# A change to a kernel

A Trainium2 kernel in raw Bass. Each change is traced through the code before it is run; then its result is given, and at the end why.

## The inputs

From the reference program:

~~~python
D_MODEL = 1024
BATCH = 1
SEQ = 256
DEPTH = 2
CHUNK = 64
Q_BLOCK = 128
HEAD_DIM = 64
H_SPARSE = 8
H_FOX = 8
H_IDX = 8
D_IDX = 64
TOPK_MAX = 256
ROPE_THETA = 500000.0
ROT_DIM = HEAD_DIM // 4
ROT_DIM_IDX = D_IDX // 4
D_FF = 2816
CONV_W = 3
N_BRANCH = 2
EPS = 1e-6
NEG_INF = -1e30
W_SPARSE = H_SPARSE * HEAD_DIM
W_FOX = H_FOX * HEAD_DIM
IN_SPLITS = (W_SPARSE, HEAD_DIM, HEAD_DIM, H_IDX * D_IDX, D_IDX, H_IDX,
             W_FOX, W_FOX, W_FOX, H_FOX, N_BRANCH * D_MODEL)
N_IN = W_SPARSE + 2 * HEAD_DIM + H_IDX * D_IDX + D_IDX + H_IDX + 3 * W_FOX + H_FOX + N_BRANCH * D_MODEL
N_BRANCH_2 = 5
BRANCH_W = D_MODEL // 4
HG_HEADS = 4
HG_DK = BRANCH_W // HG_HEADS
HG_CHUNK = 64
CONF_K = 31
SC_K = 3
AT_HEADS = 4
AT_KV_HEADS = 2
AT_HD = BRANCH_W // AT_HEADS
AT_BLOCK = 128
AT_WINDOW = 128
REL_BUCKETS = 32
REL_MAX_DIST = 128
MEM_LEN = 256
MEM_HEADS = 4
MEM_HD = BRANCH_W // MEM_HEADS
IN_WIDTH = sum(IN_COLS)
F32 = jnp.float32
_drawn_inputs = setup_inputs
def setup_inputs(seed=0):
    out = dict(first_inputs(seed))
    for name, value in second_inputs(seed + 1).items():
        if name != "x":
            out[name + "_2"] = value
    return out
def setup_inputs(seed=0):
    import zlib
    import numpy as np
    out = dict(_drawn_inputs(seed))
    spreads = {}
    factors = {'conf_dw_b_2': 10.362,
     'conf_ln_b_2': 18.98,
     'attn_sink_2': 39.475,
     'mem_norm_2': 8.0,
     'hg_lb_logits_2': 7.636,
     'hg_onorm_2': 4.532,
     'conf_ln_g_2': 7.125,
     'rel_bias_2': 4.856}
    for name, (base, spread) in spreads.items():
        noise = np.random.default_rng([zlib.crc32(name.encode()), seed]).standard_normal(out[name].shape)
        drawn = base * np.exp(spread * noise) if base else spread * noise
        out[name] = jnp.asarray(drawn.astype(out[name].dtype))
    for name, factor in factors.items():
        out[name] = (out[name] * factor).astype(out[name].dtype)
    return out
~~~

## The kernel

This version passes the check below. Parts that the changes do not touch are left out, as marked.

~~~python
from contextlib import ExitStack
import numpy as np
import concourse.bass as bass
from concourse import mybir
F32 = mybir.dt.float32
F32R = mybir.dt.float32r
I32 = mybir.dt.int32
U8 = mybir.dt.uint8
ACT = mybir.ActivationFunctionType
ALU = mybir.AluOpType
AX_X = mybir.AxisListType.X
P = 128
S = 256
D = 1024
KD = D // P
NT = S // P
L1 = 2
L2 = 2
EPS = 1e-6
# ... lines 20 to 35 left out
RING = 5
SPLIT = 6
BANKS = 7
SUB = 8
POOL_EVERY = 2
POOL_KT = 1
# ... lines 42 to 47 left out
class Step:
    def __init__(self, kind, subs, first, l=None, t=None, j=None, i=None, k=None, n=None, v=None, W=None,
                 H=None, q=None, a=None, hs=None, g=None, e=None, ps=None, psb=None, what=None, name=None,
                 src=None, after=None, prev=None, mode=None, hn=None, which=None, chunk=None, part=None,
                 eng=None, nv=None, np_=None, atts=None, pair=None, grp=None, turned=None, hp=None, slot=None,
# ... lines 53 to 55 left out
        self.kind, self.subs, self.first, self.upto = kind, subs, first, None
        self.l, self.t, self.j, self.i, self.k, self.n, self.v = l, t, j, i, k, n, v
        self.W, self.H, self.q, self.a, self.hs, self.g, self.e = W, H, q, a, hs, g, e
        self.ps, self.psb, self.what, self.name, self.src, self.after, self.prev = ps, psb, what, name, src, after, prev
        self.mode, self.hn, self.which, self.chunk, self.part, self.eng, self.nv = mode, hn, which, chunk, part, eng, nv
        self.np_, self.atts, self.pair, self.grp, self.turned, self.hp, self.slot = np_, atts, pair, grp, turned, hp, slot
        self.values, self.norms, self.tp, self.pvs, self.base, self.br, self.other = values, norms, tp, pvs, base, br, other
        self.scale, self.lag, self.dir, self.prevn, self.k0, self.k1, self.ys = scale, lag, dir, prevn, k0, k1, ys
        self.gate, self.sc_taken, self.last_ready = gate, sc_taken, last_ready
class Plan:
    def __init__(self):
        self.steps, self.chunks, self.blocks = [], [], []
# ... lines 68 to 71 left out
        self.counts = {}
    def count(self, name, by=1):
        was = self.counts.get(name, 0)
        self.counts[name] = was + by
        return was
# ... lines 77 to 102 left out
    def add(self, kind, subs=(), **more):
        st = Step(kind, list(subs), self.first, **more)
        if st.subs:
            for b, _ in st.subs:
                self.block_last[b] = st.last_ready
            b, o = st.subs[-1]
            self.first = b + 1 if o == SUB - 1 else b
        self.steps.append(st)
        return st
def tile_cols(name, lead, pieces, rows=D, row0=0):
    return [(name, lead, row0 + k * P, pieces) for k in range(rows // P)]
def plan():
    p = Plan()
    def fm(kind, tile, **more):
        b = p.full_bank()
        return p.add(kind, subs=tile, ps=b, last_ready=b.ready, **more)
    def plain(name, lead, c0, n, rows=D):
# ... lines 120 to 128 stand in the diff
    queue = []
    def reduce_mod():
        if state["summed"]:
            l, g, nv, np_ = state["summed"]
            state.update(summed=None, red=p.full_bank())
            p.add("modred", ps=state["red"], psb=p.full_bank(), l=l, g=g, nv=nv, np_=np_)
            state["red"] = p.steps[-1].psb
    def some_mod(n=1):
        reduce_mod()
        for _ in range(min(n, len(queue))):
            l, g, part = queue.pop(0)
            mod(l, g, part, "dve")
    def att(name, l, t, H, W, slot, after, values):
        a = p.count("att")
        hs = p.count("att_heads", H)
        prev = state.get(("L", slot))
# ... lines 145 to 149 left out
        return dict(name=name, l=l, t=t, H=H, W=W, slot=slot, a=a, hs=hs, values=values)
    def att_out(c, mid=None):
        mid = list(mid or [])
        H = c["H"]
# ... lines 154 to 178 left out
    def stats(after, src, tiles=None):
        i = p.count("norm")
        for k in range(KD + 1):
            if tiles and k < KD:
                after.append(tiles(k))
            if k:
# ... lines 185 to 204 stand in the diff
        def pair(kind, tiles, **more):
            us = []
            for t in range(NT):
                b = p.full_bank()
                st = p.add(kind, subs=tiles[0] + tiles[1] if t == NT - 1 else [], ps=b, last_ready=b.ready,
                           t=t, pair=tiles[0][0][0], l=l, n=2, **more)
# ... lines 211 to 230 left out
        def idx(t):
# ... lines 232 to 285 left out
        for j in range(KF):
# ... lines 287 to 289 left out
            last_up = p.add("up", prev=last_up if j else None, subs=t[0] + t[1], last_ready=b.ready, ps=a, psb=b, j=j, l=l, n=p.count("up"))
            if j % 4 == 2 and queue and queue[0][0] == l:
                some_mod()
        p.add("upend", l=l, prev=last_up)
        while queue and queue[0][0] == l:
            some_mod()
        reduce_mod()
# ... lines 297 to 303 stand in the diff
                return early[j]
            ps = fm("dn", dn[j], j=j, l=l).ps
            some_mod()
            return ps
        x_stats = stats([], "x", down)
        reduce_mod()
    plan2(p, fm, plain, norm, stats, att, att_out, att_turn, x_stats)
    return p
def plan2(p, fm, plain, norm, stats, att, att_out, att_turn, x_stats):
# ... lines 313 to 316 left out
    def token_tiles(tiles, n, **more):
        us = []
        for t in range(NT):
            b = p.full_bank()
            p.add("tm", subs=[s for x in tiles for s in x] if t == NT - 1 else [], ps=b, last_ready=b.ready, t=t,
                  pair=tiles[0][0][0], n=n, q=0, **more)
            us.append(b)
        return us
# ... lines 325 to 334 stand in the diff
    kv_taken[1] += token_tiles(v1, 2, what="mv", l=1, src="mem")
    state = dict(z=None, lag=False, br=[None] * 4, brn=[0] * 4)
    hgo = [None]
    def z(name, l, proj, after, scale):
        for j in range(2):
            b = p.full_bank()
            n = p.count("z")
# ... lines 342 to 370 left out
    for l in range(L2):
# ... lines 372 to 421 left out
            def add():
                st = p.add("hgs", l=l, v=v, e=[p.full_bank() for _ in range(2)], after=[])
                sc_taken.extend(st.e)
# ... lines 425 to 465 left out
        norm("z", None, "z", stats([], "z", lambda j: fm("wo2", wo[j], j=j, l=l, i=p.counts["norm"] - 1).ps), l=l)
        x_after = [("xz", l * KD + k + 1) for k in range(KD)]
def schedule():
    p = plan()
    for b in range(1, len(p.blocks)):
        if p.block_last[b] is None:
            p.block_last[b] = p.block_last[b - 1]
# ... lines 473 to 479 stand in the diff
                order.append(p.block_chunk[n])
# ... lines 481 to 486 stand in the diff
    for st in p.steps:
        if st.kind == "mod":
            st.chunk = place[st.chunk]
# ... lines 490 to 529 left out
CO, N_CO = const_layout()
# ... lines 531 to 568 left out
def lay_out(a):
# ... lines 570 to 572 left out
    for c, (kind, what) in enumerate(p.chunks):
        if kind == "mod":
            l, g, part = what
# ... lines 576 to 627 left out
class Chain:
    def __init__(self, engine, sem):
        self.engine, self.sem, self.n = engine, sem, 0
    def inc(self, ins):
        self.n += 1
        return ins.then_inc(self.sem, 1)
    def wait(self):
        self.engine.wait_ge(self.sem, self.n)
HI_ORDER = (0, 1, 2, 3, 7, 4, 5, 6)
KV = KD - POOL_KT
def program(nc, weights, small, const, levels, buckets, far, x_t, mem_t, pos, scratch, out):
    p = schedule()
    ctx = ExitStack()
    with ctx:
        def sb(name, shape, dt=F32):
            return ctx.enter_context(nc.sbuf_tensor(name, shape, dt))
        def sem(name):
            return ctx.enter_context(nc.semaphore(name))
        ring = [sb(f"ring{i}", [P, 2 * SUB * P]) for i in range(RING)]
# ... lines 647 to 651 left out
        hb = sb("h_val", [P, KD, S])
        modacc = sb("modacc", [P, 4, 256])
# ... lines 654 to 658 left out
        gp = sb("gain", [P, L1, 2, KD])
        mean2 = sb("mean2", [P, S])
        rpow = sb("rpow", [P, S])
        rsq = sb("rsq", [P, S])
        rinv_t = sb("rinv_t", [P, S])
        trig = sb("trig", [P, 2, NT, 8])
        stats8 = sb("stats8", [P, 6, 2, 8])
        tiny = sb("tiny", [P, 4])
        lbv = sb("lbv", [P, 8, 4])
        nsink = sb("nsink", [P, L2, 4])
# ... lines 669 to 723 left out
        rsqm = place("rsq_mem", [P, S], 57344)
# ... lines 725 to 745 left out
        ang = place("ang", [P, 6, NT, 8], 58112)
# ... lines 747 to 749 left out
        sums = ctx.enter_context(nc.psum_tensor("sums", [P, 512], F32))
        loaded = [sem(f"chunk_loaded{i}") for i in range(RING)]
        small_in = sem("small_in")
        setup_in = sem("setup_in")
        rel_ready = sem("rel_ready")
        x_in = sem("x_in")
        w_hi = sem("w_hi_done")
# ... lines 757 to 762 stand in the diff
        vec = sem("vector_order")
        sca = sem("scalar_order")
        gps = sem("gpsimd_order")
        sq_done = sem("squares_done")
        sq_sum = sem("squares_summed")
        sums_ready = sem("sums_ready")
        mean_ready = sem("mean_ready")
        ln_done = sem("ln_done")
        guess_done = sem("guess_done")
        rsq_ready = sem("rsq_ready")
        hval_v = sem("h_val_by_vector")
# ... lines 774 to 778 left out
        angle = sem("angle_ready")
        trig_done = sem("trig_done")
# ... lines 781 to 806 left out
        lb_diff = sem("lb_diff_ready")
        lb_exp = sem("lb_exp_done")
# ... lines 809 to 838 left out
        def ss(name, i=0, n=1):
            return sm[:, SM[name][0] + i:SM[name][0] + i + n]
        ident, ones, one2 = cc("ident"), co[:, CO["one"][0]:CO["one"][0] + P], cc("one")
# ... lines 842 to 848 left out
        def wait_loaded(engine, c):
            engine.wait_ge(loaded[c % RING], 16 * (c // RING + 1))
# ... lines 851 to 854 left out
        def heads_q(st):
# ... lines 856 to 861 left out
            if st.name == "mem":
                return (lambda h: mqT[half(h), h // 2, t * P:t * P + P], lambda h: mkT[half(h), st.l, h // 2, :],
                        lambda k, h: mv[:, st.l, k, h * DH:h * DH + DH])
            if st.name == "win":
                return (lambda h: aqT[half(h), h // 2, t * P:t * P + P], lambda h: akT[half(h), h // 2, :],
# ... lines 867 to 872 stand in the diff
                return
            if st.k == 1 and st.i:
                engine.wait_ge(rsq_ready, st.i)
            if st.k > 1:
                engine.wait_ge(sq_sum, (KD - 1) * st.i + st.k - 1)
            engine.tensor_tensor(mean2[:], hb[:, 0, :] if st.k == 1 else mean2[:], hb[:, st.k, :],
                                 ALU.add).then_inc(sq_sum, 1)
# ... lines 880 to 918 left out
        def _(pe):
# ... lines 920 to 924 left out
            def wait_h(hn, k):
                if k < KV:
                    pe.wait_ge(h_lo_v, hn * KV + k + 1)
                else:
                    pe.wait_ge(h_lo_p, hn * POOL_KT + k - KV + 1)
            def linear(to, subs, hi, lo, first=0, made=None, count=0):
                new = fresh.pop(hi.name, None)
                for i, (b, o) in enumerate(subs):
                    if new is not None:
                        wait_h(new, i)
                    if made is not None:
                        pe.wait_ge(made, count + i + 1)
# ... lines 937 to 958 left out
                last.then_inc(ready, 1)
            def setup(st):
# ... lines 961 to 969 stand in the diff
                    pe.wait_ge(o_norm, st.atts)
                pe.wait_ge(sq_sum, (KD - 1) * (st.i + 1))
                pe.matmul(sums[:, 0:S], ones, mean2[:], start=True, stop=True).then_inc(sums_ready, 1)
            def norm(st):
                if st.hn is not None:
                    fresh[output_of(st)[1].name] = st.hn
            def modred(st):
                for i, u in enumerate((st.ps, st.psb)):
                    to = claim(u)
                    if i == 0:
# ... lines 980 to 987 stand in the diff
                to = claim(st.ps)
                pe.wait_ge(rope_done, 2 * st.l + st.grp + 1)
# ... lines 990 to 995 left out
            def cum(st):
# ... lines 997 to 1001 left out
            def idx(st):
# ... lines 1003 to 1067 left out
            def dn(st):
# ... lines 1069 to 1073 left out
            def tm(st):
# ... lines 1075 to 1087 left out
            def lnsum(st):
                to = claim(st.ps)
                pe.wait_ge(ln_sq if st.i else conf_conv, st.l + 1)
                src = ctmp if st.i else cc_
# ... lines 1092 to 1124 left out
            def hgn(st):
                to = claim(st.ps)
                pe.wait_ge(hg_sq, st.l + 1)
                pe.matmul(to[:], blocks64, hb[:, 2:4, :].rearrange("p g s -> p (g s)"), start=True,
# ... lines 1129 to 1135 stand in the diff
            for st in p.steps:
                if st.kind in do:
                    do[st.kind](st)
        @block.scalar
        def _(act):
            split = [0]
            def split_to(n):
                while split[0] <= n:
# ... lines 1144 to 1146 left out
                        act.wait_ge(ready, p.block_last[b - SPLIT])
                        if b - SPLIT in p.padding:
                            act.wait_ge(*lo_of(b - SPLIT))
# ... lines 1150 to 1159 stand in the diff
                if st.src == "z":
                    return
                if st.i == 0 and st.k == 0:
                    act.wait_ge(small_in, 32)
                if st.k == 0 and st.hn:
                    act.wait_ge(h_lo_v, st.hn * KV)
                if st.k == KV and st.hn:
                    act.wait_ge(h_lo_p, st.hn * POOL_KT)
                if st.after is None:
                    act.wait_ge(x_in if st.src == "x" else mem_in, 16)
                elif isinstance(st.after, tuple):
                    act.wait_ge(x_norm if st.after[0] == "xn" else x_z, st.after[1])
# ... lines 1172 to 1184 stand in the diff
                        if k < KV:
                            act.wait_ge(hval_v, st.hn * KV + k + 1)
                        else:
                            act.wait_ge(hval_p, st.hn * POOL_KT + k - KV + 1)
                        shift = gain(k)[1]
                        if k < KV and shift is not None:
                            act.activation(hi[:, k, :], v[:, k, :], ACT.Identity, bias=shift).then_inc(h_hi, 1)
                        else:
                            act.activation(hi[:, k, :], v[:, k, :], ACT.Copy).then_inc(h_hi, 1)
            def tm(st):
# ... lines 1195 to 1197 left out
                if st.what in ("qi", "qa"):
                    h = 4 * st.q + (10 if st.what == "qa" else 0)
                    m = act.activation(R[:, t, h:h + 4, :], f[:, 0:256].rearrange("p (h d) -> p h d", d=DH), ACT.Copy,
                                       scale=0.125 if st.what == "qa" else 1.0)
# ... lines 1202 to 1213 left out
            def decay(st):
                act.wait_ge(f_abs, st.l + 1)
                act.activation(fln[:], fab[:], ACT.Exp, scale=-1.0).then_inc(f_exp, 1)
                act.wait_ge(f_exp, st.l + 1)
                act.activation(fln[:], fln[:], ACT.Ln, bias=1.0).then_inc(f_log, 1)
            def idx(st):
# ... lines 1220 to 1222 left out
                act.activation(relu[:, st.n % 2, :].rearrange("p (e w) -> p e w", e=2)[:, :, 0:st.W],
                               bank[st.ps.bank][:].rearrange("p (e w) -> p e w", e=2)[:, :, 0:st.W], ACT.Relu,
                               scale=0.125).then_inc(taken[st.ps.bank], 1)
            def tr(st):
# ... lines 1227 to 1231 left out
            def qkf(st):
                wait_ready(act, st.ps)
                to = qf if st.what == "q" else kf
                act.activation(to[:, st.j, :], bank[st.ps.bank][:, 0:S], ACT.Copy,
                               scale=0.125 if st.what == "q" else 1.0).then_inc(taken[st.ps.bank], 1)
            def gate1(st):
# ... lines 1238 to 1240 left out
                act.activation(sig[:, st.j, :], bank[st.ps.bank][:, 0:S], ACT.Tanh,
                               scale=0.5).then_inc(taken[st.ps.bank], 1)
# ... lines 1243 to 1261 left out
            def ot(st):
# ... lines 1263 to 1269 left out
                act.activation(OH[:, st.base:st.base + n, st.t * P:st.t * P + P],
                               bank[st.ps.bank][:, 0:n * P].rearrange("p (j q) -> p j q", q=P),
                               ACT.Copy).then_inc(o_hi, 1)
            def y1(st):
                if st.br:
                    act.wait_ge(y_sum, st.n + 1)
                    act.activation(MH[:, st.j, :], ysum[:, 4 + st.j % 2, :], ACT.Copy, scale=0.5).then_inc(m_hi, 1)
            def up_tanh(prev):
                wait_taken(act, prev.ps)
                j = prev.j
                act.activation(th[:, j % 3, :], up_a[:, j % 3, :], ACT.Tanh, scale=0.5).then_inc(tanh_done, 1)
            def up_hi(l, j):
                n = l * KF + j
                act.wait_ge(glu, n + 1)
                act.activation(AH[:, j, :], av[:, j % 3, :], ACT.Copy).then_inc(a_hi, 1)
            def up(st):
                for u, to, c in ((st.ps, up_a, st.j), (st.psb, up_b, KF + st.j)):
                    wait_ready(act, u)
                    act.activation(to[:, st.j % 3, :], bank[u.bank][:, 0:S], ACT.Identity,
                                   scale=ss(("conv_w", st.l, 2), c), bias=ss(("conv_b", st.l), c)).then_inc(tap, 1)
# ... lines 1290 to 1300 left out
            def load_bias(st):
                if st.after is not None:
                    wait_ready(act, st.after)
                else:
                    act.wait_ge(x_norm, KD)
# ... lines 1306 to 1314 stand in the diff
                to = {"mk": mkT[:, st.l, j, :], "mq": mqT[:, j, :], "aq": aqT[:, j, :], "ak": akT[:, j, :],
                      "sb": sbv[:, j, :], "sc": ctmp[:, j, :], "ca": cc_[:, j, :], "hq": hq[:, j, :]}[st.what]
                act.activation(to, bank[st.ps.bank][:, 0:S], ACT.Copy,
                               scale=0.125 if st.what in ("mq", "aq") else 1.0).then_inc(taken[st.ps.bank], 1)
            def cb(st):
                wait_ready(act, st.ps)
                act.activation(ctmp[:, st.j, :], bank[st.ps.bank][:, 0:S], ACT.Tanh, scale=0.5).then_inc(
                    taken[st.ps.bank], 1)
            def hf(st):
                wait_ready(act, st.ps)
                act.activation(EX[:, st.dir, st.j, :], bank[st.ps.bank][:, 0:S], ACT.Exp,
                               scale=-1.0).then_inc(taken[st.ps.bank], 1)
            def z_hi(prev):
                act.wait_ge(y_val, prev.n + 1)
                act.activation(YH[:, prev.slot, :], yv[:, prev.n % 2, :], ACT.Copy).then_inc(y_hi, 1)
            def z(st):
                wait_ready(act, st.ps)
                act.activation(thz[:, st.n % 2, :], bank[st.ps.bank][:, 0:S], ACT.Tanh, scale=0.5).then_inc(z_tanh, 1)
# ... lines 1333 to 1336 left out
            def gate2(st):
# ... lines 1338 to 1340 left out
                act.activation(sig2[:, st.j % 4, :], bank[st.ps.bank][:, 0:S], ACT.Tanh,
                               scale=0.5).then_inc(taken[st.ps.bank], 1)
            def m2_high(l, j):
                act.wait_ge(macc_done, (l * GATED + GATED - 1) * KD + j + 1)
                act.activation(YH[:, j, :], macc[:, j, :], ACT.Copy, scale=0.5).then_inc(m2_hi, 1)
# ... lines 1346 to 1350 left out
            def wo2(st):
# ... lines 1352 to 1355 left out
                act.activation(hb[:, st.j, :], f, ACT.Square).then_inc(sq_done, 1)
                act.activation(macc[:, st.j, :], f, ACT.Copy, scale=ss(("npost", st.l), st.j)).then_inc(
                    taken[st.ps.bank], 1)
            def lnsum(st):
# ... lines 1360 to 1362 left out
                else:
                    act.activation(rpow[:], mean2[:], ACT.Ln).then_inc(ln_log, 1)
                    act.wait_ge(ln_log, st.l + 1)
                    act.activation(rpow[:], rpow[:], ACT.Exp, scale=-0.5).then_inc(ln_guess, 1)
            def lnend(st):
                act.wait_ge(ln_n, st.l + 1)
                act.activation(ctmp[:], cc_[:], ACT.Tanh, scale=0.5).then_inc(ln_tanh, 1)
            def hgscan(st):
                act.wait_ge(f_ready, st.l + 1)
                act.activation(EX[:], EX[:], ACT.Ln).then_inc(f_ln, 1)
            def hgd(st):
                act.wait_ge(e_diff, st.n + 1)
                act.activation(EX[:], EX[:], ACT.Exp).then_inc(e_done, 1)
            def hgo(st):
                wait_taken(act, st.ps)
                act.activation(hb[:, 2:4, :], hb[:, 0:2, :], ACT.Square).then_inc(hg_sq, 1)
            def hgn(st):
                wait_taken(act, st.ps)
# ... lines 1381 to 1387 stand in the diff
            for st in p.steps:
                split_to(st.upto)
                if st.kind in do:
                    do[st.kind](st)
        @block.vector
        def _(ve):
            own = Chain(ve, vec)
            split = [0]
            def split_to(n):
                while split[0] <= n:
                    b = split[0]
                    if b % POOL_EVERY != POOL_EVERY - 1:
                        ve.wait_ge(w_hi, b + 1)
                        ve.tensor_tensor(WL[:, b % SPLIT], ring_half(b), WH[:, b % SPLIT].bitcast(F32),
                                         ALU.subtract).then_inc(w_lo_v, 1)
                    split[0] += 1
            def tt(o, a, b, op):
# ... lines 1405 to 1410 stand in the diff
                for h in range(4):
                    m = ve.tensor_copy(relr[:, h, :], sm[0:BUCKETS, SM["rel"][0] + h:SM["rel"][0] + h + 1]
# ... lines 1413 to 1420 left out
                own.wait()
# ... lines 1422 to 1429 left out
                for i in range(2):
                    step(ve.scalar_tensor_tensor(ang[:, 4 + i], ang[:, 2 + i], -c1, ang[:, 0], ALU.mult, ALU.add))
                    step(ve.scalar_tensor_tensor(ang[:, 4 + i], ang[:, 2 + i], -c2, ang[:, 4 + i], ALU.mult, ALU.add))
                    step(ve.scalar_tensor_tensor(ang[:, 4 + i], ang[:, 2 + i], -c3, ang[:, 4 + i], ALU.mult, ALU.add))
                step(ve.tensor_scalar(ang[:, 5], ang[:, 5], float(np.pi / 2), None, ALU.add))
                ve.tensor_scalar(ang[:, 4:6], ang[:, 4:6], 3.141592, -3.141592, ALU.min, ALU.max).then_inc(angle, 1)
                for h, u in enumerate(st.e):
                    wait_ready(ve, u)
                    tt(line[:, h, :], bank[u.bank][:], fart[:], ALU.add).then_inc(taken[u.bank], 1)
# ... lines 1439 to 1444 stand in the diff
                w = ring[st.chunk % RING][:].rearrange("p (k c) -> p k c", c=256)
# ... lines 1446 to 1454 stand in the diff
                    if k < KD - 1:
                        step(m)
                m.then_inc(mod_v, 1)
            def modred(st):
# ... lines 1459 to 1463 left out
                wait_taken(ve, st.psb)
                step(tt(modv[:, st.l, st.g, :], modsum[:], ss(("mod_b", st.l, st.g), 0, KD), ALU.add))
# ... lines 1466 to 1486 stand in the diff
                        if shift is None:
                            tt(lo[:, k, :], v[:, k, :], hi[:, k, :].bitcast(F32), ALU.subtract).then_inc(h_lo_v, 1)
                        else:
                            ve.scalar_tensor_tensor(lo[:, k, :], v[:, k, :], shift, hi[:, k, :].bitcast(F32), ALU.add,
                                                    ALU.subtract).then_inc(h_lo_v, 1)
                    for k in range(KV + 3):
                        if k < KV:
                            ve.scalar_tensor_tensor(v[:, k, :], src[:, k, :], gain(k)[0], rs[:], ALU.mult,
                                                    ALU.mult).then_inc(hval_v, 1)
                        if k >= 3:
                            part(k - 3)
                if st.mode == "final":
                    for k in range(KD):
                        ve.scalar_tensor_tensor(x[:, k, :], x[:, k, :], ss("final_g", k), rsq[:], ALU.mult,
                                                ALU.mult).then_inc(x_norm, 1)
                elif st.mode == "z":
                    for k in range(KD + 2):
                        if k < KD:
                            own.inc(tt(macc[:, k, :], macc[:, k, :], rsq[:], ALU.mult))
                        if k >= 2:
# ... lines 1507 to 1513 stand in the diff
                    wait_taken(ve, u)
                if st.l == 0 and st.grp == 0:
                    ve.wait_ge(trig_done, 1)
                hs = slice(10 * st.grp, 10 * st.grp + 10)
                def tab(i, t):
                    return trig[:, i, t:t + 1, :].broadcast_to([P, 10, 8])
# ... lines 1520 to 1525 left out
                own.wait()
# ... lines 1527 to 1532 left out
            def decay(st):
# ... lines 1534 to 1539 left out
            def cum(st):
                ve.wait_ge(f_log, st.l + 1)
                own.inc(ve.scalar_tensor_tensor(lf16[:, :, 0:8], fx[:], 0.0, fln[:], ALU.min, ALU.subtract))
                ve.scalar_tensor_tensor(lf16[:, :, 8:16], fx[:], 0.0, fln[:], ALU.min,
                                        ALU.subtract).then_inc(decay_ready, 1)
            def decay2(st):
# ... lines 1546 to 1559 left out
            def idx(st):
                wait_taken(ve, st.ps)
                for e, h in enumerate(pair_heads(st.hp)):
                    src = relu[:, st.n % 2, e * S:e * S + st.W]
# ... lines 1564 to 1674 left out
            def dn(st):
# ... lines 1676 to 1684 left out
            def up_lo(l, j):
                ve.wait_ge(a_hi, l * KF + j + 1)
                tt(AL[:, j, :], av[:, j % 3, :], AH[:, j, :].bitcast(F32), ALU.subtract).then_inc(a_lo, 1)
# ... lines 1688 to 1698 left out
                if st.j >= 3:
                    up_lo(st.l, st.j - 3)
            def upend(st):
# ... lines 1702 to 1727 stand in the diff
                    wait_taken(ve, u)
                if st.j == 0:
# ... lines 1730 to 1733 left out
            def sconv(st):
                own.wait()
                for u in st.after:
                    wait_taken(ve, u)
                for k in range(SC_K):
# ... lines 1739 to 1745 left out
                    own.wait()
                step(tt(sbv[:], sbv[:], ctmp[:], ALU.mult))
            def cb(st):
# ... lines 1749 to 1755 left out
            def cconv(st):
# ... lines 1757 to 1771 left out
            def lnsum(st):
# ... lines 1773 to 1789 left out
            def lnend(st):
# ... lines 1791 to 1801 left out
            def hgf(st):
# ... lines 1803 to 1882 left out
            def z(st):
# ... lines 1884 to 1887 left out
                src = {"mem": ypre["mem"], "at": ypre["at"], "sc": sbv, "cf": cc_, "hg": hb}[st.name][:, st.j, :]
# ... lines 1889 to 1896 left out
            def m2_low(l, j):
                ve.wait_ge(m2_hi, l * KD + j + 1)
                ve.scalar_tensor_tensor(YL[:, j, :], macc[:, j, :], 0.5, YH[:, j, :].bitcast(F32), ALU.mult,
                                        ALU.subtract).then_inc(m2_lo, 1)
            def br(st):
# ... lines 1902 to 1910 left out
                else:
                    ve.scalar_tensor_tensor(g, g, 1.0, f, ALU.add, ALU.mult).then_inc(taken[st.ps.bank], 1)
                    if st.i == GATED - 1 and st.j:
                        m2_low(st.l, st.j - 1)
                    wait_taken(ve, st.ps)
# ... lines 1916 to 1924 stand in the diff
                if st.kind in do:
                    do[st.kind](st)
        @block.gpsimd
        def _(po):
            own = Chain(po, gps)
            split = [0]
            def split_to(n):
                while split[0] <= n:
                    b = split[0]
                    if b % POOL_EVERY == POOL_EVERY - 1:
                        po.wait_ge(w_hi, b + 1)
                        po.tensor_tensor(WL[:, b % SPLIT], ring_half(b), WH[:, b % SPLIT].bitcast(F32),
                                         ALU.subtract).then_inc(w_lo_p, 1)
                    split[0] += 1
            def step(ins):
                own.inc(ins)
                own.wait()
            def mod(st):
                if st.eng != "pool":
                    return
                w = ring[st.chunk % RING][:].rearrange("p (k c) -> p k c", c=256)
                if st.n == 0:
                    po.wait_ge(small_in, 32)
                wait_loaded(po, st.chunk)
                if st.prev is not None:
                    wait_ready(po, st.prev)
                for k in range(KD):
                    own.inc(po.tensor_scalar(w[:, k], w[:, k], ss("c", k), None, ALU.mult))
                own.wait()
                step(po.tensor_tensor(w[:, 0:4], w[:, 0:4], w[:, 4:8], ALU.add))
                step(po.tensor_tensor(w[:, 0:2], w[:, 0:2], w[:, 2:4], ALU.add))
                po.tensor_tensor(modacc[:, st.part, :], w[:, 0], w[:, 1], ALU.add).then_inc(mod_p, 1)
# ... lines 1957 to 1964 stand in the diff
                    step(po.tensor_tensor(v[:, k, :], src[:, k, :], rs[:], ALU.mult))
                    g, s = gain(k)
                    po.tensor_scalar(v[:, k, :], v[:, k, :], g, s, ALU.mult,
                                     ALU.bypass if s is None else ALU.add).then_inc(hval_p, 1)
                for k in range(KV, KD):
# ... lines 1970 to 1976 stand in the diff
                split_to(st.upto)
                if st.kind in do:
                    do[st.kind](st)
# ... lines 1980 to 1992 left out
~~~

## The check

Each version is built for the chip and then run in the instruction-level simulator with its race detector on. The run must end, and the outputs must be finite and agree with the reference within bounds. A version can fail by a data race, a semaphore race, a deadlock, NaN or inf, wrong values, a read of memory that it has not written, or a refusal by the build. The simulator fills memory that was never written with NaN and refuses most reads of bytes that still belong to an earlier tile. The race detector takes semaphore waits and drains, with what follows from them, as order. Queue order serves between TensorE's matmuls and transposes, except in the row-tile case below; on another engine it does not order a compute instruction's write after an earlier compute instruction's read, whatever the distance. It also counts as data races, when nothing orders them, two engines on one PSUM bank and 32-partition quadrant, reads included; two matmuls from different row tiles of one tiling mode into one bank and quadrant; and two Pool instructions in which different Q7 cores both read or both write the same 16 partitions, the cores being counted from each operand's start partition. A wait on an engine's compute instruction covers its earlier compute instructions. Most reads of SBUF or PSUM bytes last written under another tensor's name are refused, padding included.

## Change 1, to the kernel above

~~~diff
--- before.py
+++ after.py
@@ -120,9 +120,10 @@
         return p.matrix([tile_cols(name, lead, [(c0 + P * j, P)], rows) for j in range(n)])
     mods = {}
     state = dict(red=None, summed=None)
-    def mod(l, g, part, eng):
+    def mod(l, g, part, eng, scaled=False):
         p.chunks.append(("mod", (l, g, part)))
-        p.add("mod", chunk=len(p.chunks) - 1, l=l, g=g, part=part, eng=eng, n=p.count("mod" + eng), prev=state["red"])
+        p.add("mod", chunk=len(p.chunks) - 1, l=l, g=g, part=part, eng=eng, n=p.count("mod" + eng), prev=state["red"],
+              scale=p.count("scaled") if scaled else None)
         mods[len(p.chunks) - 1] = p.steps[-1]
         if part == 3:
             state["summed"] = (l, g, p.counts["moddve"], p.counts.get("modpool", 0))
@@ -185,20 +186,25 @@
                 p.add("stat", k=k - 1, i=i, atts=p.counts.get("att", 0), src=src, hn=p.counts.get("h_norm", 0),
                       after=after[k - 1] if after else None)
         return i
-    def norm(kind, after, src, i=None, **more):
+    def root(i, mode):
+        p.add("root", i=i, atts=p.counts.get("att", 0), mode=mode)
+    def norm(kind, after, src, i=None, rooted=False, **more):
         if i is None:
             i = stats(after, src)
+        if not rooted:
+            root(i, kind)
         hn = p.count("h_norm") if kind in ("mod", "gain", "mem", "mem2") else None
         p.add("norm", mode=kind, i=i, hn=hn, src=src, **more)
     x_stats = stats(None, "x")
+    root(x_stats, "mod")
     for g in (0, 1):
         for part in range(4):
-            mod(0, g, part, "pool" if part == 0 else "dve")
+            mod(0, g, part, "dve", scaled=part % 2 == 1)
         reduce_mod()
     queue += [(0, g, part) for g in (2, 4, 3, 5) for part in range(4)]
     queue += [(1, g, part) for g in (0, 1, 2, 4, 3, 5) for part in range(4)]
     for l in range(L1):
-        norm("mod", None, "x", x_stats, l=l, which=0)
+        norm("mod", None, "x", x_stats, rooted=l == 0, l=l, which=0)
         c1 = p.matrix([tile_cols("w_in", l, [(OKI, DH), (OK_, DH)]),
                        tile_cols("w_in", l, [(OV, DH), (OWI, N_IDX), (OF, N_FOX)])])
         qi = plain("w_in", l, OQI, 4)
@@ -297,7 +303,7 @@
         dn = p.matrix([tile_cols("w_down", l, [(P * j, P)], FF) for j in range(KD)])
         early = []
         if l == L1 - 1:
-            early = [fm("dn", dn[j], j=j, l=l).ps for j in range(2)]
+            early = [fm("dn", dn[j], j=j, l=l).ps for j in range(4)]
             norm("mem", None, src="mem", l=0)
         def down(j):
             if j < len(early):
@@ -325,10 +331,10 @@
     k0, v0 = two("w_mem_kv_2", 0, 0), two("w_mem_kv_2", 0, BW)
     kv_taken = [[fm("p2", k0[j], what="mk", j=j, l=0, src="mem").ps for j in range(2)]]
     norm("final", None, "x", x_stats, l=0)
-    p.add("load_bias", l=0, after=None)
     kv_taken[0] += token_tiles(v0, 2, what="mv", l=0, src="mem")
     first = stats([("xn", k + 1) for k in range(KD)], "x")
-    norm("mem2", None, "mem", -1, l=1)
+    p.add("load_bias", l=0, after=None)
+    norm("mem2", None, "mem", -1, rooted=True, l=1)
     norm("gain", None, "x", first, l=0)
     k1, v1 = two("w_mem_kv_2", 1, 0), two("w_mem_kv_2", 1, BW)
     kv_taken.append([fm("p2", k1[j], what="mk", j=j, l=1, src="mem").ps for j in range(2)])
@@ -473,7 +479,6 @@
             p.padding.add(b)
     order, n, begun = [], 0, False
     for st in p.steps:
-        begun = begun or st.kind == "norm"
         st.upto = min(st.first + SPLIT, len(p.blocks)) - 1 if begun else -1
         while n <= st.upto:
             if p.block_chunk[n] not in order:
@@ -481,6 +486,7 @@
             n += 1
         if st.kind == "mod":
             order.append(st.chunk)
+        begun = begun or st.kind == "norm"
     place = {c: i for i, c in enumerate(order)}
     p.chunks = [p.chunks[c] for c in order]
     p.block_chunk = [place[c] for c in p.block_chunk]
@@ -757,6 +763,7 @@
         w_lo_v = sem("w_lo_by_vector")
         w_lo_p = sem("w_lo_by_gpsimd")
         mod_v = sem("mod_summed_by_vector")
+        scaled = sem("mod_scaled")
         mod_p = sem("mod_summed_by_gpsimd")
         ready = sem("bank_ready")
         taken = [sem(f"bank_taken{i}") for i in range(BANKS)]
@@ -867,6 +874,10 @@
                         lambda k, h: avt[:, k, h // 2 * DH:h // 2 * DH + DH])
             return (lambda h: qaT[half(h), h // 2, t * P:t * P + P], lambda h: qaT[half(h), 4, 0:W],
                     lambda k, h: Va[:, k, :])
+        def accumulator(st):
+            return hb[:, 0:4, :] if (st.l, st.g) == (0, 1) else modacc
+        def by_vector(st):
+            return isinstance(st.after, tuple) and st.after[0] == "xn"
         def add_square(engine, st):
             engine.wait_ge(sq_done, st.i * KD + st.k + 1)
             if st.k == 0:
@@ -961,9 +972,7 @@
                 pe.wait_ge(rel_ready, 1)
                 for h, u in enumerate(st.e):
                     pe.matmul(claim(u)[:], relr[:, h, :], bkt[:], start=True, stop=True).then_inc(ready, 1)
-            def stat(st):
-                if st.k < KD - 1:
-                    return
+            def root(st):
                 if st.i > 0:
                     pe.wait_ge(mean_ready, st.i)
                 if st.atts > 0:
@@ -980,8 +989,9 @@
                         pe.wait_ge(mod_v, st.nv)
                         if st.np_:
                             pe.wait_ge(mod_p, st.np_)
+                    acc = accumulator(st)
                     for j in range(4):
-                        m = pe.transpose(to[:, j * P:j * P + P], modacc[:, 2 * i + j // 2, (j % 2) * P:(j % 2 + 1) * P],
+                        m = pe.transpose(to[:, j * P:j * P + P], acc[:, 2 * i + j // 2, (j % 2) * P:(j % 2 + 1) * P],
                                          ident)
                     m.then_inc(ready, 1)
             def tr(st):
@@ -1129,7 +1139,7 @@
                           stop=True).then_inc(ready, 1)
             def from_h(st):
                 linear(claim(st.ps)[:, 0:S], st.subs, XH, XL).then_inc(ready, 1)
-            do = dict(setup=setup, stat=stat, norm=norm, modred=modred, tm=tm, tr=tr,
+            do = dict(setup=setup, root=root, norm=norm, modred=modred, tm=tm, tr=tr,
                       cum=cum, idx=idx, qkf=from_h, gate1=from_h, lg=lg, tp=tp, pv=pv, ot=ot, y1=y1, wo1=wo1, up=up,
                       dn=dn, p2=p2, sv=from_h, cb=from_h, hf=from_h, z=z, gate2=from_h, br=br, wo2=wo2, lnsum=lnsum,
                       hgs=hgs, hgo=hgo, hgn=hgn)
@@ -1150,10 +1160,12 @@
                     act.activation(WH[:, b % SPLIT], ring_half(b), ACT.Copy).then_inc(w_hi, 1)
                     split[0] += 1
             def setup(st):
+                act.wait_ge(angle, 1)
+                act.activation(trig[:], ang[:, 4:6], ACT.Sin).then_inc(trig_done, 1)
+                act.wait_ge(lb_diff, 1)
+                act.activation(lbv[:, 4:6, :], lbv[:, 4:6, :], ACT.Exp).then_inc(lb_exp, 1)
                 act.wait_ge(line_ready, 4)
                 act.dma_start(scratch.ap(), line[:]).then_inc(line_out, 16)
-                act.wait_ge(angle, 1)
-                act.activation(trig[:], ang[:, 4:6], ACT.Sin).then_inc(trig_done, 1)
             for buffer, source in ((x, x_t), (posi, pos), (bkt, buckets), (fart, far), (levf, levels)):
                 act.dma_start(buffer[:], source).then_inc(x_in if buffer is x else setup_in, 16)
             def stat(st):
@@ -1172,13 +1184,21 @@
                 else:
                     wait_taken(act, st.after)
                 act.activation(hb[:, st.k, :], src_of(st.src)[:, st.k, :], ACT.Square).then_inc(sq_done, 1)
+            def mod(st):
+                if st.scale is None:
+                    return
+                w = ring[st.chunk % RING][:].rearrange("p (k c) -> p k c", c=256)
+                wait_loaded(act, st.chunk)
+                for k in range(KD):
+                    m = act.activation(w[:, k], w[:, k], ACT.Copy, scale=ss("c", k))
+                m.then_inc(scaled, 1)
+            def root(st):
+                act.activation(tiny[:, 1:2], ones[:, 0:1], ACT.Ln)
+                act.wait_ge(mean_ready, st.i + 1)
+                act.activation(rpow[:], mean2[:], ACT.Ln).then_inc(ln_done, 1)
+                act.wait_ge(ln_done, st.i + 1)
+                act.activation(rpow[:], rpow[:], ACT.Exp, scale=-0.5).then_inc(guess_done, 1)
             def norm(st):
-                if st.mode != "mem2":
-                    act.activation(tiny[:, 1:2], ones[:, 0:1], ACT.Ln)
-                    act.wait_ge(mean_ready, st.i + 1)
-                    act.activation(rpow[:], mean2[:], ACT.Ln).then_inc(ln_done, 1)
-                    act.wait_ge(ln_done, st.i + 1)
-                    act.activation(rpow[:], rpow[:], ACT.Exp, scale=-0.5).then_inc(guess_done, 1)
                 if st.hn is not None:
                     v, hi, lo, rs, gain = output_of(st)
                     for k in HI_ORDER:
@@ -1306,9 +1326,6 @@
                 for t in range(NT):
                     src = bass.AP(scratch, 2 * P - 1 - t * P, [[4 * 512 - 1, P], [512, 4], [1, S]])
                     act.dma_start(posb[:, t], src).then_inc(bias_in, 16)
-                if st.l == 0:
-                    act.wait_ge(lb_diff, 1)
-                    act.activation(lbv[:, 4:6, :], lbv[:, 4:6, :], ACT.Exp).then_inc(lb_exp, 1)
             def p2(st):
                 wait_ready(act, st.ps)
                 j = st.j
@@ -1381,7 +1398,7 @@
                 act.activation(hb[:, 6:8, :], hb[:, 4:6, :], ACT.Ln).then_inc(hg_log, 1)
                 act.wait_ge(hg_log, st.l + 1)
                 act.activation(hb[:, 6:8, :], hb[:, 6:8, :], ACT.Exp, scale=-0.5).then_inc(hg_guess, 1)
-            do = dict(setup=setup, stat=stat, norm=norm, tm=tm, decay=decay, idx=idx, tr=tr, qkf=qkf, gate1=gate1,
+            do = dict(setup=setup, mod=mod, stat=stat, root=root, norm=norm, tm=tm, decay=decay, idx=idx, tr=tr, qkf=qkf, gate1=gate1,
                       ex=ex, tp=tp, ot=ot, y1=y1, up=up, upend=upend, load_bias=load_bias, p2=p2, cb=cb, hf=hf, z=z,
                       zend=zend, gate2=gate2, br=br, m2end=m2end, wo2=wo2, lnsum=lnsum, lnend=lnend, hgscan=hgscan,
                       hgd=hgd, hgo=hgo, hgn=hgn)
@@ -1405,6 +1422,24 @@
                 return ve.tensor_tensor(o, a, b, op)
             def step(ins):
                 own.inc(ins)
+                own.wait()
+            def bounds():
+                lb = [ss(("lb", l), 0, 4) for l in range(L2)]
+                step(tt(lbv[:, 6, :], lb[0], lb[1], ALU.max))
+                own.inc(tt(lbv[:, 4, :], lb[0], lbv[:, 6, :], ALU.subtract))
+                own.wait()
+                tt(lbv[:, 5, :], lb[1], lbv[:, 6, :], ALU.subtract).then_inc(lb_diff, 1)
+                ve.wait_ge(lb_exp, 1)
+                step(tt(lbv[:, 6, :], lbv[:, 4, :], lbv[:, 5, :], ALU.add))
+                step(ve.reciprocal(lbv[:, 7, :], lbv[:, 6, :]))
+                own.inc(tt(lbv[:, 4, :], lbv[:, 4, :], lbv[:, 7, :], ALU.mult))
+                step(tt(lbv[:, 5, :], lbv[:, 5, :], lbv[:, 7, :], ALU.mult))
+                own.inc(tt(lbv[:, 0, :], lbv[:, 4, :], lbv[:, 4, :], ALU.subtract))
+                step(tt(lbv[:, 6, :], lbv[:, 4, :], lbv[:, 5, :], ALU.add))
+                step(tt(lbv[:, 1, :], lbv[:, 6, :], lbv[:, 4, :], ALU.subtract))
+                own.inc(ve.tensor_scalar(lbv[:, 2:4, :], lbv[:, 0:2, :], -1.0, 1.0, ALU.mult, ALU.add))
+                for l in range(L2):
+                    own.inc(ve.tensor_scalar(nsink[:, l, :], ss(("sink", l), 0, 4), -1.0, None, ALU.mult))
                 own.wait()
             def setup(st):
                 ve.wait_ge(setup_in, 64)
@@ -1439,6 +1474,7 @@
                 for u in st.e:
                     wait_taken(ve, u)
                 ve.sem_inc(line_ready, 4)
+                bounds()
             def mod(st):
                 if st.eng != "dve":
                     return
@@ -1446,9 +1482,17 @@
                 if st.n == 0:
                     ve.wait_ge(small_in, 32)
                 wait_loaded(ve, st.chunk)
-                if st.part == 0 and st.prev is not None:
+                if st.part == 0 and st.prev is not None and accumulator(st) is modacc:
                     wait_ready(ve, st.prev)
-                to = modacc[:, st.part, :]
+                to = accumulator(st)[:, st.part, :]
+                if (st.l, st.g, st.part) == (0, 1, 0):
+                    ve.wait_ge(sq_sum, KD - 1)
+                if st.scale is not None:
+                    ve.wait_ge(scaled, st.scale + 1)
+                    step(tt(w[:, 0:4], w[:, 0:4], w[:, 4:8], ALU.add))
+                    step(tt(w[:, 0:2], w[:, 0:2], w[:, 2:4], ALU.add))
+                    tt(to, w[:, 0], w[:, 1], ALU.add).then_inc(mod_v, 1)
+                    return
                 step(ve.tensor_scalar(to, w[:, 0], ss("c", 0), None, ALU.mult))
                 for k in range(1, KD):
                     m = ve.scalar_tensor_tensor(to, w[:, k], ss("c", k), to, ALU.mult, ALU.add)
@@ -1466,21 +1510,21 @@
                 if st.g in (1, 4):
                     own.inc(ve.scalar_tensor_tensor(gp[:, st.l, st.g // 4, :], modv[:, st.l, st.g, :], 1.0,
                                                     ss(("norm_g", st.l, st.g // 4), 0, KD), ALU.add, ALU.mult))
-            def root(i, to, n=D):
-                ve.wait_ge(sums_ready, i + 1)
-                ve.tensor_scalar(mean2[:], sums[:, 0:S], 1.0 / n, EPS, ALU.mult, ALU.add).then_inc(mean_ready, 1)
-                ve.wait_ge(mean_ready, i + 1)
-                ve.wait_ge(guess_done, i + 1)
+            def root(st):
+                ve.wait_ge(sums_ready, st.i + 1)
+                ve.tensor_scalar(mean2[:], sums[:, 0:S], 1.0 / D, EPS, ALU.mult, ALU.add).then_inc(mean_ready, 1)
+                ve.wait_ge(mean_ready, st.i + 1)
+                ve.wait_ge(guess_done, st.i + 1)
                 step(tt(rinv_t[:], rpow[:], rpow[:], ALU.mult))
                 step(ve.scalar_tensor_tensor(rinv_t[:], rinv_t[:], -0.5, mean2[:], ALU.mult, ALU.mult))
+                to = rsqm if st.mode == "mem" else rsq
                 ve.scalar_tensor_tensor(to[:], rinv_t[:], 1.5, rpow[:], ALU.add, ALU.mult).then_inc(rsq_ready, 1)
-                ve.wait_ge(rsq_ready, i + 1)
+                ve.wait_ge(rsq_ready, st.i + 1)
             def norm(st):
-                if st.mode != "mem2":
-                    root(st.i, rsqm if st.mode == "mem" else rsq)
                 if st.hn is not None:
                     v, hi, lo, rs, gain = output_of(st)
                     src = src_of(st.src)
+                    own.wait()
                     def part(k):
                         ve.wait_ge(h_hi, st.hn * KD + HI_ORDER.index(k) + 1)
                         shift = gain(k)[1]
@@ -1507,7 +1551,7 @@
                             ve.wait_ge(vec, own.n - min(2, KD + 1 - k))
                             tt(x[:, k - 2, :], x[:, k - 2, :], macc[:, k - 2, :], ALU.add).then_inc(x_z, 1)
             def stat(st):
-                if isinstance(st.after, tuple):
+                if by_vector(st):
                     add_square(ve, st)
             def rope(st):
                 for u in st.after:
@@ -1702,26 +1746,6 @@
                 up_glu(st.l, KF - 1)
                 for j in range(KF - 3, KF):
                     up_lo(st.l, j)
-            def load_bias(st):
-                if st.l:
-                    return
-                lb = [ss(("lb", l), 0, 4) for l in range(L2)]
-                step(tt(lbv[:, 6, :], lb[0], lb[1], ALU.max))
-                own.inc(tt(lbv[:, 4, :], lb[0], lbv[:, 6, :], ALU.subtract))
-                own.wait()
-                tt(lbv[:, 5, :], lb[1], lbv[:, 6, :], ALU.subtract).then_inc(lb_diff, 1)
-                ve.wait_ge(lb_exp, 1)
-                step(tt(lbv[:, 6, :], lbv[:, 4, :], lbv[:, 5, :], ALU.add))
-                step(ve.reciprocal(lbv[:, 7, :], lbv[:, 6, :]))
-                own.inc(tt(lbv[:, 4, :], lbv[:, 4, :], lbv[:, 7, :], ALU.mult))
-                step(tt(lbv[:, 5, :], lbv[:, 5, :], lbv[:, 7, :], ALU.mult))
-                own.inc(tt(lbv[:, 0, :], lbv[:, 4, :], lbv[:, 4, :], ALU.subtract))
-                step(tt(lbv[:, 6, :], lbv[:, 4, :], lbv[:, 5, :], ALU.add))
-                step(tt(lbv[:, 1, :], lbv[:, 6, :], lbv[:, 4, :], ALU.subtract))
-                own.inc(ve.tensor_scalar(lbv[:, 2:4, :], lbv[:, 0:2, :], -1.0, 1.0, ALU.mult, ALU.add))
-                for l in range(L2):
-                    own.inc(ve.tensor_scalar(nsink[:, l, :], ss(("sink", l), 0, 4), -1.0, None, ALU.mult))
-                own.wait()
             def sv(st):
                 wait_ready(ve, st.ps)
                 for u in st.after:
@@ -1916,9 +1940,9 @@
                     tt(macc[:, st.j, :], macc[:, st.j, :], g, ALU.add).then_inc(macc_done, 1)
             def m2end(st):
                 m2_low(st.l, KD - 1)
-            do = dict(setup=setup, mod=mod, modred=modred, norm=norm, stat=stat, rope=rope, decay=decay, cum=cum, decay2=decay2,
+            do = dict(setup=setup, mod=mod, modred=modred, root=root, norm=norm, stat=stat, rope=rope, decay=decay, cum=cum, decay2=decay2,
                       idx=idx, topk=topk, lg=lg, ex=ex, tp=tp, no=no, ot=ot, y1=y1, wo1=wo1, dn=dn, up=up, upend=upend,
-                      load_bias=load_bias, sv=sv, sconv=sconv, cb=cb, cconv=cconv, lnsum=lnsum, lnend=lnend, hgf=hgf,
+                      sv=sv, sconv=sconv, cb=cb, cconv=cconv, lnsum=lnsum, lnend=lnend, hgf=hgf,
                       hgscan=hgscan, hgd=hgd, hgm=hgm, hgs=hgs, hgo=hgo, hgn=hgn, z=z, zend=zend, br=br, m2end=m2end)
             for st in p.steps:
                 split_to(st.upto)
@@ -1957,8 +1981,7 @@
             def norm(st):
                 if st.hn is None:
                     return
-                if st.mode != "mem2":
-                    po.wait_ge(rsq_ready, st.i + 1)
+                po.wait_ge(hval_v, st.hn * KV + 1)
                 v, hi, lo, rs, gain = output_of(st)
                 src = src_of(st.src)
                 for k in range(KV, KD):
@@ -1970,7 +1993,7 @@
                     po.wait_ge(h_hi, st.hn * KD + HI_ORDER.index(k) + 1)
                     po.tensor_tensor(lo[:, k, :], v[:, k, :], hi[:, k, :].bitcast(F32), ALU.subtract).then_inc(h_lo_p, 1)
             def stat(st):
-                if not isinstance(st.after, tuple):
+                if not by_vector(st):
                     add_square(po, st)
             do = dict(mod=mod, norm=norm, stat=stat)
             for st in p.steps:
~~~

### Trace

1. Hunks in order.
- `mod` gains `scaled`, with `scale` counted from 0.
- `root` becomes its own step. `x_stats` is rooted before the mods; all first mods go to "dve", with parts 1 and 3 scaled.
- Early `dn` goes from 2 to 4 banks.
- `load_bias` moves after the `first` stats.
- `begun` turns true after the norm step.
- New: semaphore `scaled`, `accumulator` (`hb[:, 0:4]` for (0,1)) and `by_vector`.
- PE: `root` replaces `stat`; `modred` reads `acc`.
- Scalar: `setup` reordered, new `mod` and `root`; the lb Exp moves.
- Vector: `bounds` moves into `setup`; scaled mod path; `root` split out; `own.wait()` in `norm`.
- Pool: `norm` waits `hval_v`; the "xz" stats move to Pool.

2. Root 0. Pool adds squares k=1..7, each with one `sq_sum` increment, reaching 7. PE waits `(KD - 1) * (0 + 1)` = 7, then increments `sums_ready`. Vector waits 1, writes `mean2` and sets `mean_ready` 1. Scalar waits 1 and runs Ln and Exp to `guess_done` 1. Vector then sets `rsq_ready` 1. No engine in this ring waits on a later step. The Ln on `ones` follows scalar's `small_in, 32`, taken in stat i=0 k=0. PE's use of `ones` follows through `sq_sum`. This closes.

3. Scaled mods. Parts 1 and 3 of g=0 have scale 0 and 1; those of g=1 have 2 and 3. Scalar waits `wait_loaded(act, st.chunk)` and scales w[:,0..7] in place; its eighth instruction increments `scaled`. Vector waits `st.scale + 1` = 1,2,3,4. `if st.scale is None` handles scale 0 correctly. Can vector read a slice still being written? A wait on the eighth instruction covers the seven before it. The sums are 4+4, 2+2 and 1+1 columns with `step` between them, so all eight products are added. The result increments `mod_v` once, as the unscaled path does, so `nv` is 4 and then 8. A Copy with a [P,1] scale already appears in `wo2`. The ring release lies in left-out lines; a `mod_v` count covers scalar's accesses too, because vector waited on `scaled`.

4. `hb` as accumulator. Shapes: `hb` is [P,8,256] and `modacc` is [P,4,256], so `acc[:, 2 * i + j // 2, ...]` reaches indices 0..3 in both. Who else touches hb 0..3? Scalar squares wrote them and Pool read them. Vector waits `sq_sum, KD - 1` before part 0, and the seventh addition stands after all the others through its own `sq_sum` waits. PE reads after `mod_v` 8. The next `hb` writer may be norm 0 on vector. Vector's `modred` follows PE's output, and `wait_taken(ve, st.psb)` stands before norm; a taken psb implies finished transposes. Pool writes only k=7.

5. Is `modacc` reused safely after (0,1) skips its wait? Mod (0,2,0) has `prev` = the psb of modred (0,1), and `accumulator(st) is modacc` holds, so `wait_ready` runs. PE finished the (0,0) transposes earlier. Mod (0,1,0) does not write `modacc` at all.

6. Gains at norm 0. `gp` is written with `own.inc` in modred (0,1). The root that used to wait after it has moved ahead, so is the gain unfenced? The new `own.wait()` in vector's norm covers it. Pool reads gain, shift, `rsq` and x after `hval_v, st.hn * KV + 1`, whose increment comes from an instruction issued after that wait. Scalar's bias read follows `hval_v`, and its k=7 copy follows `hval_p`.

7. Does the new Pool wait close a cycle? Vector writes v0..v3 and then `part(0)` waits h_hi +1, needing only v0. `part(4)` needs HI index 5, hence k=7 from Pool. Pool needs only v0 on vector. For "mem2" the same holds with `KV` = 7 increments per hn. The wait adds order to what was free before.

8. Root displaced from stats. At layer 1 PE's sum now runs after `reduce_mod`, and for "final" after some p2 steps. `mean2` must stay intact until then; the next stats write it at k=1 only after `rsq_ready, st.i`. In the `first`/mem2/gain sequence the sum also comes after mem2, while `mean2` is untouched by mem2. Could mem2's v be `hb`, overwriting squares? `output_of` is left out. Vector's k=7 add waits for the k=6 one, so hb 0..6 are free, and Pool's k=7 write is held longer than before, when mem2 had no wait.

9. "xz" stats on Pool. k=1 waits `rsq_ready, st.i`, so the z root has finished with `mean2` on every engine and previous `sq_sum` increments are complete. k=2..7 chain by `sq_sum`. Vector increments only the `first` stats, and a `rsq_ready` wait separates both hand-overs. Scalar overwrites hb[:,k] after `x_z`, which follows the z root and so all of Pool's earlier reads. Later `hb` writers follow the next root, whose sum waited for all seven additions.

10. Setup. Vector sets `angle`, adds the line, increments `line_ready` by 4, then `bounds` sets `lb_diff` and waits `lb_exp`. Scalar waits `angle`, does Sin, waits `lb_diff`, does Exp, waits `line_ready` 4. Scalar's DMA wait sits after the Exp, and vector increments `line_ready` before `bounds`, so both proceed. PE's four claims depend only on earlier steps. `bounds` reads `sm`; the setup step's place is left out, but the lines from `setup_in, 64` straight to the `relr` copy read `sm` as well. If setup follows the first mods, `ve.wait_ge(small_in, 32)` closes it. `lbv` and `nsink` are own tensors, and the final `own.wait()` stands.

11. `load_bias` waits `x_norm, KD` as before; the "xn" stats on scalar wait the same counts. `bias_in` keeps its number of increments. Its vector half is gone along with both matching semaphores' old users, so `lb_diff` and `lb_exp` are each raised once.

12. Early `dn` of 4: four of the seven banks, each taken by vector's `dn`, before the mem stats. Later stats wait `wait_taken` on these uses, whose counts only grow. mod (1,5) was reduced before, so the gates exist.

13. `begun`: at the first norm upto is -1, then first+5 at the next step. Mods precede, so the chunk order stays 8 mods and then blocks. Norm needs no split weights, and every matmul step comes after.

14. Weighing. No certain fault was found. The riskiest new access is vector's write of `hb[:, 0:4]`, closed by `ve.wait_ge(sq_sum, KD - 1)` and, towards norm, by modred's waits. The residue lies in left-out code: the ring release, `output_of` and the place of setup. The forecast is a pass.

Verdict before the run: it passes the check (chance of passing: 83 in 100).

### Result

The version passed the check.

## Why change 1 passed

A near version read memory that it had not written, or went out of bounds:

~~~text
RuntimeError: Attempt to read data for sbuf tensor gain (id: 23) accessed memory that's uninitialized
~~~

From that version to this one:

~~~diff
--- before.py
+++ after.py
@@ -1525,4 +1525,5 @@
                     v, hi, lo, rs, gain = output_of(st)
                     src = src_of(st.src)
+                    own.wait()
                     def part(k):
                         ve.wait_ge(h_hi, st.hn * KD + HI_ORDER.index(k) + 1)
@@ -1981,6 +1982,5 @@
                 if st.hn is None:
                     return
-                if st.mode != "mem2":
-                    po.wait_ge(rsq_ready, st.i + 1)
+                po.wait_ge(hval_v, st.hn * KV + 1)
                 v, hi, lo, rs, gain = output_of(st)
                 src = src_of(st.src)
~~~

Before the change, vector's `norm` called `root(...)`. The waits in its `step` calls covered the gain write in `modred`, which only does `own.inc(...)` on `gp`, and Pool was released by `rsq_ready` afterwards. Now root 0 runs before the eight first mods, so `rsq_ready` reaches 1 before `gp` is written.

In the near version Pool's norm 0 waited only for `po.wait_ge(rsq_ready, st.i + 1)`, that is 1, which was met before `gp` was written. It could then reach `gain(k)` for k = 7 too soon. The message says that tensor `gain`, the SBUF name of `gp`, was read uninitialized. It does not name the reader: Pool is likely, while vector's own read had also lost its fence.

Two lines hold the order here. `own.wait()` makes vector wait for every counted write, `gp` included, before norm's first multiply. `po.wait_ge(hval_v, st.hn * KV + 1)` starts Pool only after that multiply: for hn = 0 the value is 1. Vector raises it without needing Pool, so no cycle forms.

The deciding rule, that unsynchronized engines need a wait for a cross-engine dependency, is in the Trainium skill's overview of the engines. The DRAIN warning on its VectorE page says the same of vector's own read after write. The uninitialized-read failure is the simulator's message. Neither line was removed alone (not run).

On a chip. No chip run of this version is shown, and a pass in the simulator leaves that open.

The trace in hindsight. The forecast was right. Step 6 decided it: it saw that the root's waits had moved ahead of the `gp` write, and closed both readers with the two lines of the near diff; step 7 excluded a cycle.

Step 13 is false in "every matmul step comes after": root 0's `pe.matmul(sums[:, 0:S], ones, mean2[:]` and the transposes of two `modred` steps precede the first norm. They use no split weights, so its conclusion stands.

Step 14 ranked the `hb` accumulator as riskiest; the near run shows the gain read broke. The pass settles, for the simulator, the doubts about ring release, `output_of` and the place of setup. Steps 3, 4, 8, 10 and 12 rested partly on left-out lines.

To carry over. When a change moves a block of waits ahead of other writes, list every value those waits also covered, such as a gain written with a bare `own.inc`. Then find a new wait for each reader, on the same engine and on others.
